# A change to a kernel

A Trainium2 kernel in Tile. Each change is traced through the code before it is run; then its result is given, and at the end why.

## The inputs

From the reference program:

~~~python
D_MODEL = 1024
BATCH = 1
SEQ = 512
DEPTH = 1
GRID_W = 64
CTX_LEN = 256
NA_HEADS = 8
NA_HEAD_DIM = 64
NA_WIN_ROWS = 8
NA_WIN_COLS = 16
GDN_HEADS = 4
GDN_HEAD_DIM = 128
GDN_CONV = 5
GDN_CHUNK = 64
D_FF = 2816
N_MOD = 9
ROPE_THETA = 10000.0
LN_EPS = 1e-6
NORM_EPS = 1e-6
DEEPNORM_ALPHA = (2 * DEPTH) ** 0.25
DEEPNORM_BETA = (8 * DEPTH) ** -0.25
NA_W = NA_HEADS * NA_HEAD_DIM
GDN_W = GDN_HEADS * GDN_HEAD_DIM
IN_SIZES = (NA_W, NA_W, NA_W, 3 * GDN_W, GDN_W, 2 * GDN_HEADS, 2 * GDN_HEADS, D_MODEL, D_MODEL)
kernel_name = 'hybrid_natten_gdn_macaron_dit_layer'
_drawn_inputs = setup_inputs
def setup_inputs(seed: int = 0) -> dict:
    key = jax.random.key(seed)
    ks = jax.random.split(key, 22)
    f32 = jnp.float32
    def nrm(k, shape, scale=1.0):
        return jax.random.normal(k, shape, f32) * scale
    n_in = sum(IN_SIZES)
    dt = jnp.exp(jax.random.uniform(ks[14], (DEPTH, 2, GDN_HEADS), f32, math.log(1e-3), math.log(1e-1)))
    return {
        'x': nrm(ks[0], (BATCH, SEQ, D_MODEL)),
        'c': nrm(ks[1], (BATCH, D_MODEL)),
        'ctx': nrm(ks[2], (BATCH, CTX_LEN, D_MODEL)),
        'c_ctx': nrm(ks[3], (D_MODEL,)),
        'w_ada': nrm(ks[4], (DEPTH, D_MODEL, N_MOD * D_MODEL), 0.5 * D_MODEL ** -0.5),
        'b_ada': nrm(ks[5], (DEPTH, N_MOD * D_MODEL), 0.02),
        'ln_g': 1.0 + nrm(ks[6], (DEPTH, 3, D_MODEL), 0.02),
        'ln_b': nrm(ks[7], (DEPTH, 3, D_MODEL), 0.02),
        'ffn1_w_in': nrm(ks[8], (DEPTH, D_MODEL, 2 * D_FF), D_MODEL ** -0.5),
        'ffn1_w_out': nrm(ks[9], (DEPTH, D_FF, D_MODEL), DEEPNORM_BETA * D_FF ** -0.5),
        'w_in': nrm(ks[10], (DEPTH, D_MODEL, n_in), D_MODEL ** -0.5),
        'na_rpb': nrm(ks[11], (DEPTH, NA_HEADS, 2 * NA_WIN_ROWS - 1, 2 * NA_WIN_COLS - 1), 0.1),
        'gdn_conv_w': nrm(ks[12], (DEPTH, GDN_CONV, 3 * GDN_W), GDN_CONV ** -0.5),
        'gdn_a_log': jnp.log(jax.random.uniform(ks[13], (DEPTH, 2, GDN_HEADS), f32, 1.0, 16.0)),
        'gdn_dt_bias': dt + jnp.log(-jnp.expm1(-dt)),
        'gdn_norm_w': 1.0 + nrm(ks[15], (DEPTH, GDN_HEAD_DIM), 0.02),
        'w_pa': nrm(ks[16], (DEPTH, NA_W, D_MODEL), NA_W ** -0.5),
        'w_pb': nrm(ks[17], (DEPTH, GDN_W, D_MODEL), GDN_W ** -0.5),
        'w_o': nrm(ks[18], (DEPTH, D_MODEL, D_MODEL), DEEPNORM_BETA * D_MODEL ** -0.5),
        'ffn2_w_in': nrm(ks[19], (DEPTH, D_MODEL, 2 * D_FF), D_MODEL ** -0.5),
        'ffn2_w_out': nrm(ks[20], (DEPTH, D_FF, D_MODEL), DEEPNORM_BETA * D_FF ** -0.5),
    }
def setup_inputs(seed=0):
    import zlib
    import numpy as np
    out = dict(_drawn_inputs(seed))
    spreads = {}
    factors = {'ctx': 5.743,
     'c_ctx': 3.452,
     'b_ada': 7.221,
     'na_rpb': 8.0,
     'gdn_a_log': 5.941,
     'gdn_dt_bias': 3.325,
     'gdn_norm_w': 8.0}
    for name, (base, spread) in spreads.items():
        noise = np.random.default_rng([zlib.crc32(name.encode()), seed]).standard_normal(out[name].shape)
        drawn = base * np.exp(spread * noise) if base else spread * noise
        out[name] = __import__('jax').numpy.asarray(drawn.astype(out[name].dtype))
    for name, factor in factors.items():
        out[name] = (out[name] * factor).astype(out[name].dtype)
    return out
~~~

## The kernel

This version passes the check below. Parts that the changes do not touch are left out, as marked.

~~~python
from contextlib import nullcontext
import math
from contextlib import ExitStack
import numpy as np
import concourse.bass as bass
import concourse.tile as tile
from concourse import mybir
F32 = mybir.dt.float32
F32R = mybir.dt.float32r
AF = mybir.ActivationFunctionType
ALU = mybir.AluOpType
AX = mybir.AxisListType.X
PSUM = bass.MemoryType.PSUM
DRAM = bass.MemoryType.DRAM
P = 128
D = 1024
KT = D // P
NX = 512
NCT = 256
NF = 22
HF = NF // 2
EPS = 1e-6
ALPHA = 2.0 ** 0.25
NEG = -1.0e30
NA_C0 = (0, 8, 24, 32)
FWD_CH = (0, 1, 2, 3, 4, 5)
BWD_CH = (1, 0, 5, 4, 3, 2)
MSTR = P * P + P
C_MF = 0
C_MB = 128
C_U = 256
C_L = 384
C_SL = 512
C_SF = 640
C_N = 768
SEC = {"qa": 0, "ka": 512, "va": 1024, "q": 1536, "k": 2048, "v": 2560, "z": 3072, "ab": 3584, "ga": 3600, "gb": 4624}
def _win_index():
    tiles, idx = [], {}
    for name, n in (("k", 4), ("v", 4), ("q", 4), ("va", 4), ("ka", 4), ("qa", 4), ("z", 4), ("ga", 8), ("gb", 8)):
        for m in range(n):
            idx[(name, m)] = len(tiles)
            tiles.append(SEC[name] + m * P)
    return tiles, idx
WIN_COLS, WIN_IDX = _win_index()
def body(ctx, tc, I, out, dbg=None):
    nc = tc.nc
    V, S, G, T = nc.vector, nc.scalar, nc.gpsimd, nc.tensor
    dbg = dbg or {}
    def pool(name, side="left", space=None):
        kw = dict(name=name, bufs=1, reuse_waits="tile")
        if space is not None:
            kw["space"] = space
        else:
            kw["side"] = side
        g = tc.tile_pool(**kw)
        st = ExitStack()
        p = st.enter_context(g)
        return p, st.close
    uid = [0]
    def tl(p, shape, tag, bufs=1, dt=F32):
        uid[0] += 1
        return p.tile(list(shape), dt, name=f"{tag}_{uid[0]}", tag=tag, bufs=bufs)
    def tt(e, o, a, b, op):
        e.tensor_tensor(o, a, b, op)
# ... lines 65 to 68 left out
    ident_t = tl(cp, [P, P], "ident")
    ident = ident_t[:]
    one_row = tl(cp, [1, P], "one_row")
    G.memset(one_row[:], 1.0)
# ... lines 73 to 76 left out
    bcol = tl(cp, [P, 72], "bcol")
    colx = tl(cp, [P, 72], "colx")
    colc = tl(cp, [P, 72], "colc")
    marks = {}
    def rsqrt_eps(sp, src, n, scale=None, eng=G):
        ve = tl(sp, [P, n], f"ve{n}", 4)
        if scale is None:
            marks["ve"] = eng.tensor_scalar(ve[:], src, EPS, None, op0=ALU.add).ins
        else:
            G.tensor_scalar(ve[:], src, scale, EPS, op0=ALU.mult, op1=ALU.add)
        rs = tl(sp, [P, n], f"rs{n}", 4)
        G.tensor_tensor(rs[:], ve[:], mhalf[:, 0:n], ALU.pow)
        return rs
    def ln_stats(sp, src):
        st = tl(sp, [P, 2, 6], "bst", 4)
        V.bn_stats(st[:, 0, :], src[:, 0:512])
        V.bn_stats(st[:, 1, :], src[:, 512:1024])
        mv = tl(sp, [P, 2], "bmv", 4)
        V.bn_aggr(mv[:], st[:])
        return mv, rsqrt_eps(sp, mv[:, 1:2], 1, eng=V)
    def ln_norm(sp, dst, src, act=False, eng=V):
        mv, rs = ln_stats(sp, src)
        if act:
            nb = tl(sp, [P, 1], "nb", 4)
            marks["nb"] = V.tensor_scalar(nb[:], mv[:, 0:1], rs[:, 0:1], -1.0, op0=ALU.mult, op1=ALU.mult).ins
            marks["y"] = S.activation(dst, src[:], AF.Identity, bias=nb[:, 0:1], scale=rs[:, 0:1]).ins
        else:
            eng.tensor_scalar(dst, src[:], mv[:, 0:1], rs[:, 0:1], op0=ALU.subtract, op1=ALU.mult)
    def split(src, hi, lo, behind=()):
        with tc.issue_after(behind[0]) if behind and behind[0] else nullcontext():
            S.copy(hi, src)
        with tc.issue_after(behind[1]) if behind else nullcontext():
            V.tensor_tensor(lo, src, hi.bitcast(F32), ALU.subtract)
    def to_u(tp, pp, xn, uh, ul, c0, scale, shift, tag="u32", behind=()):
        u32 = tl(tp, [P, KT, P], tag)
        for hb in range(2):
            ps = tl(pp, [P, 4, P], "ps", 8)
            for q in range(4):
                k = hb * 4 + q
                T.transpose(ps[:, q, :], xn[:, k * P:(k + 1) * P], ident)
            for q in range(4):
                k = hb * 4 + q
                S.activation(u32[:, k, :], ps[:, q, :], AF.Identity, bias=shift[:, k:k + 1], scale=scale[:, k:k + 1])
            ks = slice(hb * 4, hb * 4 + 4)
            split(u32[:, ks], uh[:, ks, c0:c0 + P], ul[:, ks, c0:c0 + P], behind)
        return u32
    class Stream:
        def __init__(self, wp, srcs, bufs, ahead):
            self.wp, self.srcs, self.bufs, self.ahead = wp, list(srcs), bufs, ahead
            self.q, self.i, self.extra, self.raw, self.behind = [], 0, {}, None, {}
        def fill(self, n):
            while len(self.q) < n and self.i < len(self.srcs):
                src, p, bufs, rp, rb = self.srcs[self.i], self.wp, self.bufs, self.wp, self.bufs
                if isinstance(src, tuple):
# ... lines 131 to 134 left out
                c = src.shape[-1]
                raw = self.raw() if self.raw else tl(rp, [P, D], "wr", rb)
                nc.sync.dma_start(raw[:, 0:c], src)
                hi = tl(p, [P, D], "wh", bufs, F32R)
                lo = tl(p, [P, D], "wl", bufs, F32R)
                split(raw[:, 0:c], hi[:, 0:c], lo[:, 0:c], self.behind.get(self.i, ()))
                self.q.append((hi, lo))
                self.i += 1
        def get(self, ahead=None):
            self.fill((self.ahead if ahead is None else ahead) + 1)
            return self.q.pop(0)
    def mm3(ps, wh, wl, uh, ul, nk=KT):
        for k in range(nk):
            mm3k(ps, wh, wl, uh, ul, k, nk)
    def mm3k(ps, wh, wl, uh, ul, k, nk=KT):
        a, b = wh[:, k * P:k * P + P], wl[:, k * P:k * P + P]
        T.matmul(ps, a, uh[:, k, :], start=(k == 0), stop=False)
        T.matmul(ps, a, ul[:, k, :], start=False, stop=False)
        marks["mm"] = T.matmul(ps, b, uh[:, k, :], start=False, stop=(k == nk - 1)).ins
    def down(pp, ws, hs, ntt, kl, pre=(), between=None, after=None, pieces=0, post=(), n=None):
        banks = [[tl(pp, [P, 512], "ps", 8) for _ in range(2)] for _ in range(ntt)]
        done = [0] * ntt
        def one(i, t, wh, wl, cols=((0, 0, 512), (1, 0, 512)), first=None, last=None):
            hh, hl = hs[i]
            if first is None:
                first, last = done[t] == 0, done[t] == nk - 1
                done[t] += 1
            sl = slice(t * P, (t + 1) * P)
            for j, (a, b) in enumerate(((hh, wh), (hh, wl), (hl, wh))):
                for d, c0, c1 in cols:
                    T.matmul(banks[t][d][:, c0:c1], a[:, sl], b[:, d * 512 + c0:d * 512 + c1], start=first and j == 0, stop=last and j == 2)
        nk = n or len(hs)
        n = nk - len(pre) - len(post)
        for j, (i, w) in enumerate(list(pre) + [(i, None) for i in range(n - kl)]):
            w = w or ws.get()
            for t in range(ntt):
                one(i, t, *w)
            if between:
                between(j)
        tail = list(post)
        if kl:
            ws.fill(kl)
            tail = [(i, ws.get(0)) for i in range(n - kl, n)] + tail
        if tail:
            for t in range(ntt):
                if pieces and t == ntt - 1:
                    n = 1024 // pieces
                    for c in range(0, 1024, n):
                        for j, (i, w) in enumerate(tail):
                            one(i, t, *w, ((c // 512, c % 512, c % 512 + n),), False, j == len(tail) - 1)
                    continue
                for j, (i, w) in enumerate(tail):
                    one(i, t, *w)
                    if after:
                        after(t, j, banks[t])
        return banks, tail
    def to_row(sp, pp, cols, row):
        ps = tl(pp, [8, P], "ps", 8)
        T.transpose(ps[:], cols, ident)
        t = tl(sp, [P, D], "adap")[0:8, 0:P]
        S.activation(t, ps[:], AF.Copy, scale=0.5)
        nc.sync.dma_start(row, t)
    def bcast_row(dst, row):
        nc.sync.dma_start(dst[:], row.rearrange("k p -> (k p)")[None].broadcast_to([P, D]))
    def load_ln(p, i):
        g = tl(p, [P, D], "lng")
        b = tl(p, [P, D], "lnb")
        nc.sync.dma_start(g[:], I["ln_g"][i:i + 1, :].broadcast_to([P, D]))
        nc.sync.dma_start(b[:], I["ln_b"][i:i + 1, :].broadcast_to([P, D]))
        return g, b
    def post_ln(sp, t, g, b):
        mv, rs = ln_stats(sp, t)
        V.scalar_tensor_tensor(t[:], t[:], mv[:, 0:1], g[:], op0=ALU.subtract, op1=ALU.mult)
        marks["x2"] = V.scalar_tensor_tensor(t[:], t[:], rs[:, 0:1], b[:], op0=ALU.mult, op1=ALU.add).ins
    def ffn_unit(tp, pp, A, B, uh, ul, n, hh, hl):
        pa = tl(pp, [P, n], "ps", 8)
        pb = tl(pp, [P, n], "ps", 8)
        mm3(pa[:], A[0], A[1], uh, ul)
        mm3(pb[:], B[0], B[1], uh, ul)
        glu(tp, pa, pb, n, hh, hl)
    gated_by = [None]
    def glu(tp, pa, pb, n, hh, hl):
        s = tl(tp, [P, NX], "fs", 2)
        S.activation(s[:, 0:n], pa[:], AF.Silu)
        gated_by[0] = V.tensor_tensor(s[:, 0:n], s[:, 0:n], pb[:], ALU.mult).ins
        split(s[:, 0:n], hh[:, 0:n], hl[:, 0:n])
    def dot_cols(tp, raw, crow, col, c):
        pr = tl(tp, [P, D], "adap")
        V.scalar_tensor_tensor(pr[:], raw[:], 1.0, crow, op0=ALU.mult, op1=ALU.mult, accum_out=col[:, c:c + 1])
    def spread_crow(pp, r, w):
        ps = [tl(pp, [P, 512], "ps", PSB[0]) for _ in range(2)]
        for d in range(2):
            T.matmul(ps[d][:], one_row[:], r[0:1, w, d * 512:(d + 1) * 512], start=True, stop=True)
        for d in range(2):
            S.activation(r[:, w, d * 512:(d + 1) * 512], ps[d][:], AF.Silu)
    def ada_gen(tps, raw_of, crow):
        for sec in range(2, 9):
            which = [(0, colx)] + ([(1, colc)] if sec < 5 else [])
            sl = slice(sec * 8, sec * 8 + 8)
            for k in range(KT):
                raw = raw_of[0]()
                nc.sync.dma_start(raw[:], I["w_adaT"][sec * KT + k])
                for w, col in which:
                    dot_cols(tps[0], raw, crow[:, w], col, sec * 8 + k)
                if k < KT - 1:
                    yield
            for w, col in which:
                V.scalar_tensor_tensor(col[:, sl], col[:, sl], float(sec % 3 == 1), bcol[:, sl], op0=ALU.add, op1=ALU.add)
                if (w, sec) in gates:
                    rows_due.append((w, sec))
            yield
    def secs(col, s):
        return col[:, s * 8:s * 8 + 8]
    wp, close_wp = pool("w")
    WB = 2
    wx, close_wx = pool("w1x")
    cr, close_cr = pool("cr1")
    crow = tl(cr, [P, 2, D], "crow")
    N1 = 8
    N2 = NF - N1
    CX = 384
    L0, L1, K0, K1 = slice(0, CX), slice(CX, 2 * CX), slice(0, 4), slice(4, 8)
    up, close_up = pool("u1")
    tl(up, [P, 16], "gap")
    uh = tl(up, [P, KT, 2 * CX], "uh", 1, F32R)
    ul = tl(up, [P, KT, 2 * CX], "ul", 1, F32R)
    tl(up, [P, 48], "gap2")
    row_tile = lambda dt: tl(up, [P, 2, CX], "ur", 14, dt)
    ur = dict((k, row_tile(F32)) for j in range(4) for k in (j, j + 4))
    uxh, uxl = uh[:, :, 0:NX], ul[:, :, 0:NX]
    uch, ucl = uh[:, :, NX:], ul[:, :, NX:]
    tp, close_tp = pool("t1")
    hxp, close_hxp = pool("hx1", "right")
    st0, close_st0 = pool("st0", "right")
    raws = [0]
    def raw1():
        raws[0] += 1
        k = raws[0] % 5
        return tl(tp, [P, D], "wr") if k == 0 else tl(tp, [P, D], "ra", 2) if k > 2 else tl(wp, [P, D], "wr", WB)
    def rows(w, ks):
        return [w[k * P:(k + 1) * P, :] for k in ks]
    def tok_src(kind, t):
        return I["x" if kind == "x" else "ctx"][t * P:(t + 1) * P, :]
    xn = {"x": [], "c": []}
    def modulate_k(pp, kind, k):
        w, col, c0, n = (0, colx, 0, NX) if kind == "x" else (1, colc, NX, NCT)
        for sec in range(2):
            raw = raw1()
            nc.sync.dma_start(raw[:], I["w_adaT"][sec * KT + k])
            dot_cols(tp, raw, crow[:, w], col, sec * 8 + k)
        for sec in range(2):
            s = sec * 8 + k
            V.scalar_tensor_tensor(col[:, s:s + 1], col[:, s:s + 1], float(sec), bcol[:, s:s + 1], op0=ALU.add, op1=ALU.add)
        ps = tl(pp, [P, n], "ps", PSB[0])
        for t, x_t in enumerate(xn[kind]):
            T.transpose(ps[:, t * P:(t + 1) * P], x_t[:, k * P:(k + 1) * P], ident)
        u32 = ur[k][:].rearrange("p a n -> p (a n)")[:, c0:c0 + n]
        S.activation(u32, ps[:], AF.Identity, bias=col[:, k:k + 1], scale=col[:, 8 + k:9 + k])
        split(u32, uh[:, k, c0:c0 + n], ul[:, k, c0:c0 + n])
    def order1():
        t = lambda fs: [I["up1"][2 * f + j] for f in fs for j in range(2)]
        dn = lambda a, b: rows(I["dn1"], range(a, b))
        o = t(range(F0, N1)) + t(range(N1)) + dn(0, N1) + dn(0, N1 - 2)
        return [(w, "x") if j % 3 == 1 else w for j, w in enumerate(o)]
    def h_x():
        h = tl(hxp, [P, 2, NX], "hx", N1, F32R)
        return h[:, 0], h[:, 1]
    def h_c():
        h = tl(hcp, [P, 2, NCT], "hc", N1, F32R)
        return h[:, 0], h[:, 1]
    F0, KC, KL1, KL2 = 3, 2, 6, 6
    ADA2 = (2, 2, 2, 2, 3, 3, 3, 4, 4, 4, 4, 4, 5, 0)
    PSB = [2]
    pp0, close_pp0 = pool("pp0", space=PSUM)
    nc.scalar.dma_start(crow[0:1], I["c_row"])
    for t in range(4):
        x_t = tl(st0, [P, D], f"x{t}")[:]
        (nc.scalar if t % 2 else nc.sync).dma_start(x_t, tok_src("x", t))
        xn["x"].append(x_t)
    nc.scalar.dma_start(ident, I["ident"])
    spread_crow(pp0, crow, 0)
    for x_t in xn["x"]:
        ln_norm(tp, x_t, x_t, act=True)
    nc.sync.dma_start(bcol[:], I["b_col"])
    w0, acc0 = [], []
    raw0 = [tl(tp, [P, 3, 512], "s")[:].rearrange("p a n -> p (a n)")[:, 0:D], tl(hxp, [P, 2, NX], "hx", N1, F32R)[:].rearrange("p a n -> p (a n)").bitcast(F32)]
    def start_f(f):
        for j in range(2):
            raw = raw0[j]
            nc.sync.dma_start(raw, I["up1"][2 * f + j])
            if 2 * f + j < 3:
                hi, lo = [(tl(wp, [P, D], n, WB, F32R) if 2 * f + j < 2 else tl(wx, [P, D], n, 1, F32R))[:] for n in ("wh", "wl")]
            else:
                hi, lo = [tl(hxp, [P, 2, NX], "hx", N1, F32R)[:].rearrange("p a n -> p (a n)") for _ in range(2)]
            split(raw, hi, lo)
            w0.append((hi, lo))
            acc0.append(tl(pp0, [P, NX], "acc", 2 * F0))
    def start_mm(i, k):
        (wh, wl), ps, sl = w0[i], acc0[i][:], slice(k * P, (k + 1) * P)
        T.matmul(ps, wh[:, sl], uxh[:, k, :], start=(k == 0), stop=False)
        T.matmul(ps, wh[:, sl], uxl[:, k, :], start=False, stop=False)
        T.matmul(ps, wl[:, sl], uxh[:, k, :], start=False, stop=(k == KT - 1))
    for k in range(KT):
        modulate_k(pp0, "x", k)
        if k < F0:
            start_f(k)
        for i in range(len(w0)):
            for kk in range(0 if k < F0 and i >= 2 * k else k, k + 1):
                start_mm(i, kk)
    hx, hc = [], []
    for f in range(F0):
        hx.append(h_x())
        glu(tp, acc0[2 * f], acc0[2 * f + 1], NX, *hx[-1])
    close_pp0()
    PSB[0] = 8
    pp, close_pp = pool("pp1", space=PSUM)
    ws = Stream(wp, order1(), WB, 1)
    ws.raw = raw1
    ws.extra["x"] = (wx, 1, None, 0)
    spread_crow(pp, crow, 1)
    for t in range(2):
        raw = raw1()
        nc.sync.dma_start(raw[:], tok_src("c", t))
        xn["c"].append(tl(st0, [P, D], f"x{t}")[:])
        ln_norm(tp, xn["c"][t], raw, act=True)
    gates = {k: tl(dp, [8, P], "gate")[:] for k in ((0, 2), (1, 2), (0, 5), (0, 8))}
    ada_tp, ada_raw, rows_due = [tp], [raw1], []
    ada = ada_gen(ada_tp, ada_raw, crow)
    def ada_step(n=1):
        for _ in range(n):
            next(ada, None)
    def rows_out(pp):
        while rows_due:
            w, sec = rows_due.pop(0)
            to_row(ada_tp[0], pp, secs((colx, colc)[w], sec), gates[(w, sec)])
    for f in range(F0, N1):
        hx.append(h_x())
        ffn_unit(tp, pp, ws.get(), ws.get(), uxh, uxl, NX, *hx[-1])
        for k in range(KC * (f - F0), min(KC * (f - F0 + 1), KT)):
            modulate_k(pp, "c", k)
        if f < F0 + 2:
            ada_step()
    trow = {}
    def sums(k):
        a, b, c, d = ur[k][:, 0], ur[k][:, 1], ur[k + 4][:, 0], ur[k + 4][:, 1]
        for o, i0, i1 in ((a, b, a), (b, d, b), (d, d, a), (c, c, d)):
            V.tensor_tensor(o, i0, i1, ALU.subtract)
        split(b, uh[:, k, L1], ul[:, k, L1])
        for i, t in ((5, a), (6, d), (4, c)):
            trow[i, k] = r = row_tile(F32R)
            split(t, r[:, 0], r[:, 1])
    close_st0()
    hcp, close_hcp = pool("hc1", "right")
    for f in range(N1):
        hc.append(h_c())
        ffn_unit(tp, pp, ws.get(), ws.get(), uch, ucl, NCT, *hc[-1])
        ada_step(f < 6)
    rows_out(pp)
    accd = tl(dp, [6, P, D], "accd")
    def t_sums(j):
        if j < 4:
            sums(j)
        ada_step()
    class Seven:
        def __init__(self, f):
            self.f, self.w = f, {}
            self.ra, self.rb = tl(tp, [P, D], "ra", 2), tl(wp, [P, D], "wr", WB)
            nc.sync.dma_start(self.ra[:], I["up1"][2 * f])
            nc.sync.dma_start(self.rb[:], I["up1"][2 * f + 1])
        def keep(self, src, hi, lo, ns):
            split(src, hi, lo)
            for j, n in enumerate(ns):
                c = slice(512 * j, 512 * j + 512)
                self.w[n] = hi[:, c], lo[:, c]
        def prep_a(self):
            self.keep(self.ra[:], tl(wx, [P, D], "wh", 1, F32R)[:], tl(wx, [P, D], "wl", 1, F32R)[:], (1, 2))
        def prep_s(self):
            s, rb = sraw[0], self.rb
            V.tensor_tensor(s[:, 0:512], rb[:, 0:512], rb[:, 512:], ALU.add)
            V.tensor_tensor(s[:, 512:D], s[:, 0:512], self.ra[:, 0:512], ALU.subtract)
            self.keep(s[:, 0:D], tl(wp, [P, D], "wh", WB, F32R)[:], tl(wp, [P, D], "wl", WB, F32R)[:], (5, 6))
        def prep_3(self):
            s = sraw[0]
            V.tensor_tensor(s[:, D:], self.ra[:, 512:], s[:, 512:D], ALU.subtract)
            self.keep(s[:, D:], tl(tp, [P, 512], "fs", 2, F32R)[:], tl(tp, [P, 512], "fs", 2, F32R)[:], (3,))
        def prep_b(self):
            ra, rb = self.ra, self.rb
            V.tensor_tensor(rb[:, 0:512], ra[:, 0:512], rb[:, 0:512], ALU.subtract)
            self.keep(rb[:], tl(wp, [P, D], "wh", WB, F32R)[:], tl(wp, [P, D], "wl", WB, F32R)[:], (7, 4))
        def product(self, i):
            ps = tl(pp, [P, CX], "ps", 8)
            wh, wl = self.w[i]
            for k, (mh, ml) in enumerate(moved[i]):
                a, b = wh[:, k * P:(k + 1) * P], wl[:, k * P:(k + 1) * P]
                T.matmul(ps[:], a, mh, start=k == 0, stop=False)
                T.matmul(ps[:], a, ml, start=False, stop=False)
                T.matmul(ps[:], b, mh, start=False, stop=k == 3)
            return ps[:]
        def run(self, r):
# ... lines 434 to 444 left out
            V.tensor_tensor(c12, c21, c22, ALU.add)
            if r:
                r.prep_s()
            V.tensor_tensor(c12, c12, self.product(3), ALU.add)
            S.activation(c1[:], c1[:], AF.Silu)
            if r:
                r.prep_3()
            V.tensor_tensor(c21, c21, self.product(7), ALU.add)
            V.tensor_tensor(c22, c21, c22, ALU.add)
            V.tensor_tensor(c21, c21, self.product(4), ALU.add)
            V.tensor_tensor(c1[:], c1[:], c2[:], ALU.mult)
            nc.gpsimd.dma_start(hd[self.f - N1].rearrange("p (a n) -> p a n", a=2), c1[:])
            if r:
                r.prep_b()
    sraw = [tl(tp, [P, 3, 512], "s")[:].rearrange("p a n -> p (a n)")]
    for kind, n, hs in (("x", 4, hx), ("c", 2, hc)):
        g = [tl(tp, [P, 512], "fs", 2) for _ in range(2)]
        row = gates[(kind == "c", 2)].rearrange("k p -> (k p)")[None]
        for d in range(2):
            nc.sync.dma_start(g[d][:], row[:, d * 512:(d + 1) * 512].broadcast_to([P, 512]))
        banks, tail = down(pp, ws, hs, n, 2 if kind == "x" else 0, tail if kind == "c" else (), between=t_sums if kind == "x" else None)
        if kind == "c":
            fs = [Seven(N1), Seven(N1 + 1)]
            fs[0].prep_a()
            fs[0].prep_s()
        for t in range(n):
            xr = tl(hxp, [P, 2, NX], "hx", N1, F32R)[:].rearrange("p a n -> p (a n)").bitcast(F32)
            nc.sync.dma_start(xr, tok_src(kind, t))
            tmp = tl(tp, [P, D], "adap")
            for d in range(2):
                sl = slice(d * 512, (d + 1) * 512)
                V.tensor_tensor(tmp[:, sl], banks[t][d][:], g[d][:], ALU.mult)
                V.scalar_tensor_tensor(xr[:, sl], xr[:, sl], ALPHA, tmp[:, sl], op0=ALU.mult, op1=ALU.add)
            nc.gpsimd.dma_start(accd[t + 4 * (kind == "c")], xr)
    close_hcp()
    close_hxp()
    NHX = 9
# ... lines 482 to 484 left out
    parts = [[row_tile(F32) for _ in range(2)], [tl(sgp, [P, 2, CX], f"c{i}") for i in range(2)]]
    whole = {n: (uh[:, ks, ns], ul[:, ks, ns]) for n, ks, ns in ((1, K0, L0), (2, K1, L0), (3, K1, L1), (7, K0, L1))}
    moved = {i: [(whole[i][0][:, k], whole[i][1][:, k]) if i in whole else (trow[i, k][:, 0], trow[i, k][:, 1]) for k in range(4)] for i in range(1, 8)}
    raws2 = [0]
    def raw2():
        raws2[0] += 1
        return tl(tp, [P, D], "wr") if raws2[0] % 2 else tl(sgp, [P, D], "wr")
    ada_raw[0] = raw2
    fs[0].prep_3()
    fs[0].prep_b()
    for f in range(N2):
        fs[f].run(fs[f + 1] if f + 1 < N2 else None)
        if f + 2 < N2:
            fs.append(Seven(N1 + f + 2))
        ada_step(ADA2[f])
    for _ in ada:
        pass
    rows_out(pp)
    close_sg()
    close_tp()
    close_up()
    close_cr()
    accp, close_accp = pool("acc1")
    accx = [tl(accp, [P, D], f"ax{t}") for t in range(4)]
    for t in range(4):
        nc.gpsimd.dma_start(accx[t][:], accd[t])
    hcp, close_hcp = pool("hc1")
    lp, close_lp = pool("l1")
    gx = tl(lp, [P, D], "g")
    bcast_row(gx, gates[(0, 2)])
    x1d = tl(dp, [4, P, D], "x1d")
    def evac1(p, banks, acc, out, g):
        for d in range(2):
            sl = slice(d * 512, (d + 1) * 512)
            h = tl(p, [P, 512], "h1", 2)
            V.tensor_tensor(h[:], banks[d][:], g[:, sl], ALU.mult)
            V.tensor_tensor(out[:, sl], h[:], acc[:, sl], ALU.add)
    def finish1(p, kind, t, h):
        post_ln(p, h, lng, lnb)
        if f"x1{kind}" in dbg:
            nc.sync.dma_start(dbg[f"x1{kind}"][t * P:(t + 1) * P, :], h[:])
        y = tl(p, [P, D], "y1", 2)
        ln_norm(p, y[:], h, act=True)
        if kind == "x":
            nc.scalar.dma_start(x1d[t], h[:])
        return y
    def u2(p, pp, kind, t, y):
        uh, ul, col = (uxh, uxl, colx) if kind == "x" else (uch, ucl, colc)
        to_u(p, pp, y, uh, ul, t * P, secs(col, 4), secs(col, 3))
    wp2, close_wp2 = pool("w1b")
    NT = 4
# ... lines 536 to 539 left out
    ws.extra = {"x": (wx, 1, wp, WB), "tail": (wp2, NT, wp, WB)}
    hx, hc = [], []
    def h_load(t, src):
        nc.sync.dma_start(t[:, 1].bitcast(F32), src)
        split(t[:, 1].bitcast(F32), t[:, 0], t[:, 1])
        return t[:, 0], t[:, 1]
    def h_split(n):
        while len(hx) < min(n, N2):
            hx.append(h_load(tl(hxp, [P, 2, NX], "hx", NHX, F32R), hd[len(hx), :, 0:NX]))
    def h_split_c(n):
        while len(hc) < min(n, N2):
            hc.append(h_load(tl(hcp, [P, 2, NCT], "hc", N2, F32R), hd[len(hc), :, NX:]))
    def h_next(j):
        h_split(j + 7)
        h_split_c(2 * j + 2)
    h_split(4)
    bx, tail = down(pp, ws, hx, 4, KL1, between=h_next, n=N2)
    h_split_c(N2)
    close_hxp()
    ux, close_ux = pool("u2x", "right")
    uc, close_uc = pool("u2c", "right")
    fc, close_fc = pool("fc", "right")
    uxh = tl(ux, [P, KT, NX], "uxh", 1, F32R)
    uxl = tl(ux, [P, KT, NX], "uxl", 1, F32R)
    uch = tl(uc, [P, KT, NCT], "uch", 1, F32R)
    ucl = tl(uc, [P, KT, NCT], "ucl", 1, F32R)
    tl(uc, [P, 16], "gap")
    lng, lnb = load_ln(fc, 0)
    for t in range(4):
        evac1(lp, bx[t], accx[t], accx[t], gx)
    gc = tl(lp, [P, D], "g")
    bcast_row(gc, gates[(1, 2)])
    x1c = [tl(fc, [P, D], f"x1c{t}") for t in range(2)]
    for t in range(2):
        nc.gpsimd.dma_start(x1c[t][:], accd[4 + t])
    def between(j):
        if j in FIN1:
            t = FIN1.index(j)
            u2(fc, pp, "x", t, finish1(fc, "x", t, accx[t]))
    def after(t, j, banks):
        if j == NT - 1:
            evac1(lp, banks, x1c[t], x1c[t], gc)
    FIN1 = (0, 2, 5, 8)
    down(pp, ws, hc, 2, 0, tail[:-NT], between, after, post=tail[-NT:], n=N2)
    order = [("z", m) for m in range(4)]
    for h in range(4):
        order += [("ab", 0)] * (h == 2) + [("q", h), ("k", h), ("v", h), ("ka", h), ("va", h)]
    FILLS = [(n, 0) for n in ("qa", "ka", "va")] + [(n, m) for m in range(8) for n in ("ga", "gb")]
    FILLS += [(n, m) for m in range(1, 4) for n in ("qa", "ka", "va")]
    order += FILLS
    order += [(n, m) for n in ("pb", "pa") for m in range(8)]
    src = [I["wab"] if n == "ab" else I["w" + n][m] if n in ("pa", "pb") else I["win"][WIN_IDX[(n, m)]] for n, m in order]
    ws2 = Stream(wp, [(w, "a") if j < 24 and j % 3 == 2 else w for j, w in enumerate(src)], WB, 2)
    ws2.fill(2)
    close_wp2()
    close_lp()
    close_hcp()
    close_accp()
    close_wx()
    pm, PMB = pp, ["ps", 8]
    kcd = tl(dp, [4, P, NCT], "kcd")
    vcd = tl(dp, [4, P, 2, P], "vcd")
    obd = tl(dp, [4, P, NX], "obd")
    zd, qad, kad, vad = [tl(dp, [4, P, NX], n) for n in ("zd", "qad", "kad", "vad")]
    gcd = tl(dp, [48, P], "gcd")[:]
    gad = tl(dp, [8, P, NX], "gad")
    gbd = tl(dp, [8, P, NX], "gbd")
    ws = ws2
    names = iter(order)
    def win_w(name, m):
        assert next(names) == (name, m)
        return ws.get()
    def win_x(w, halves=1):
        px = tl(pm, [P, NX], *PMB)
        n = NX // halves
        for i in range(halves):
            mm3(px[:, i * n:(i + 1) * n], w[0], w[1], uxh[:, :, i * n:(i + 1) * n], uxl[:, :, i * n:(i + 1) * n])
        return px
    def win_c(w):
        pc = tl(pm, [P, NCT], *PMB)
        mm3(pc[:], w[0], w[1], uch, ucl)
        return pc
    def fill_spill(p, name, m, dst, parts=1):
# ... lines 623 to 629 left out
        if name == "qa":
            S.activation(t[:].rearrange("p (b r c) -> p r b c", b=4, c=16), px[:].rearrange("p (r b c) -> p r b c", b=4, c=16), AF.Copy, scale=0.125)
        elif name in ("ka", "va"):
            S.copy(t[:], px[:])
        else:
            S.activation(t[:], px[:], AF.Tanh, scale=0.5)
        if name == "z":
            V.scalar_tensor_tensor(t[:], t[:], 1.0, px[:], op0=ALU.add, op1=ALU.mult)
# ... lines 638 to 667 left out
    NR = 3
# ... lines 669 to 672 left out
    def decay():
# ... lines 674 to 680 left out
        ps = tl(pg, [P, 2, 6, 16], "pg", 5)
        for d, ch in enumerate((FWD_CH, BWD_CH)):
            for s in range(6):
                T.transpose(ps[:, d, s, :], abT[0:16, ch[s] * P:(ch[s] + 1) * P], ident[0:16, 0:16])
        ta = tl(ga_, [P, 2, 6, 4], "ta")
        for d in range(2):
            S.activation(beta[:, d], ps[:, d, :, 8 + 4 * d:12 + 4 * d], AF.Exp, scale=-1.0)
            V.tensor_tensor(ta[:, d], ps[:, d, :, 4 * d:4 * d + 4], dtb[:, None, 4 * d:4 * d + 4].to_broadcast([P, 6, 4]), ALU.add)
        V.tensor_scalar(beta[:], beta[:], 1.0, None, op0=ALU.add)
# ... lines 690 to 713 left out
        ps = tl(pg, [P, 2, 24], "pg", 5)
# ... lines 715 to 717 left out
        pt = tl(pg, [48, P], "pg", 5)
        T.transpose(pt[:], gcum[:].rearrange("p d s h -> p (d s h)"), ident)
        row = tl(ga_, [48, P], "row")
        S.copy(row[:], pt[:])
        nc.sync.dma_start(gcd, row[:])
        ps = tl(pg, [P, 2, 24], "pg", 5)
# ... lines 724 to 731 left out
    def conv(px, pc, j):
        C = tl(ga_, [P, 772], "convc", 2)
        R = convr[cvn[0] % NR]
# ... lines 735 to 744 left out
    def to_tok(C, lo, n):
        ps = tl(pg, [P, n, P], "pg", 5)
        for t in range(n):
            T.transpose(ps[:, t, :], C[:, lo + t * P:lo + (t + 1) * P], ident)
        return ps
    def l2n(ps, dst, n):
        sq = tl(ga_, [P, 4, P], "sq", 2)
        S.activation(sq[:, 0:n], ps[:], AF.Square)
        ss = tl(ga_, [P, 4], "ss", 2)
        V.tensor_reduce(ss[:, 0:n], sq[:, 0:n], AX, ALU.add)
        rs = rsqrt_eps(ga_, ss[:, 0:n], n)
        V.tensor_tensor(dst, ps[:], rs[:, :, None].to_broadcast([P, n, P]), ALU.mult)
    def rot(kn, dst):
        t1 = tl(ga_, [P, 4, P], "t1")
        t2 = tl(ga_, [P, 4, P], "t2")
        V.tensor_tensor(t1[:], kn[:], rope[:, 0], ALU.mult)
        kv = kn[:].rearrange("p t (a h f) -> p (t a) h f", a=2, h=2)
        sv = rope[:, 1].rearrange("p t (a h f) -> p (t a) h f", a=2, h=2)
        tv = t2[:].rearrange("p t (a h f) -> p (t a) h f", a=2, h=2)
        V.tensor_tensor(tv[:, :, 0], kv[:, :, 1], sv[:, :, 0], ALU.mult)
        V.tensor_tensor(tv[:, :, 1], kv[:, :, 0], sv[:, :, 1], ALU.mult)
        G.tensor_tensor(dst, t1[:], t2[:], ALU.add)
    def unit_k(h):
        w = win_w("k", h)
        C = conv(win_x(w), win_c(w), 4 + h)
        yield
        ps = to_tok(C, 0, 2)
        l2n(ps, ktok[h][:, 0:2], 2)
        ps = to_tok(C, 260, 4)
# ... lines 774 to 782 left out
    def unit_v(h):
        w = win_w("v", h)
        C = conv(win_x(w), win_c(w), 8 + h)
        yield
        for c0, lo, n in ((0, 0, 2), (2, 260, 4)):
            ps = to_tok(C, lo, n)
            S.copy(vtok[h][:, c0:c0 + n], ps[:])
    def unit_q(h):
        C = conv(win_x(win_w("q", h)), None, h)
        yield
        ps = to_tok(C, 260, 4)
        kn = tl(ga_, [P, 4, P], "kn", 2)
        l2n(ps, kn[:], 4)
        rot(kn, kn[:])
        yield
        ps = tl(pg, [P, 4, P], "pg", 5)
        for t in range(4):
            T.transpose(ps[:, t, :], kn[:, t, :], ident)
        S.activation(qT[h][:], ps[:], AF.Copy, scale=128.0 ** -0.5)
    def unit_kc(m):
        pc = win_c(win_w("ka", m))
        c = tl(ga_, [P, NCT], "vsc", 2)
        S.copy(c[:], pc[:])
        nc.sync.dma_start(kcd[m], c[:])
        yield
    def unit_vc(m):
        pc = win_c(win_w("va", m))
        c = tl(ga_, [P, NCT], "vsc", 2)
        S.copy(c[:], pc[:])
        yield
        ps = tl(pg, [P, 2, P], "pg", 5)
        for q in range(2):
            T.transpose(ps[:, q, :], c[:, q * P:(q + 1) * P], ident)
        t = tl(ga_, [P, 2, P], "vcs")
        V.tensor_copy(t[:], ps[:])
        nc.sync.dma_start(vcd[m], t[:])
    ys = []
    for m in range(4):
        for _ in fill_spill(ga_, "z", m, zd):
# ... lines 822 to 854 left out
    RATE = {"g": (2, 3.9, 0.7), "i": (1.5, 0, 0), "s": (0.7, 0.9, 0.5)}
    NBT, NAT, NT6, NTT = 8, 8, 1, 2
    last = [None]
    def mm(*a, **k):
        last[0] = T.matmul(*a, **k).ins
    def mt(*a):
        last[0] = T.transpose(*a).ins
    def fill_steps():
        dst = {"qa": qad, "ka": kad, "va": vad, "ga": gad, "gb": gbd}
        for n, m in FILLS:
            for _ in fill_spill(spool[0], n, m, dst[n], FS):
                done[0] += 1
                yield
    fills, due = fill_steps(), [0.0]
    def turn(kind, i):
        due[0] += RATE[kind][i]
        while due[0] >= 1:
            due[0] -= 1
            with tc.issue_after(last[0]):
                next(fills, None)
    def mats_of(s):
        return [(0, FWD_CH[s], 0), (0, FWD_CH[s], 1), (1, BWD_CH[s], 0), (1, BWD_CH[s], 1)]
# ... lines 877 to 920 left out
    def base_inverse(bd, rd):
        L = tl(gb_, [P, 32, 32], "L")
# ... lines 923 to 949 left out
    def inverse(bi, st, rd, Bts):
# ... lines 951 to 966 left out
        py = tl(pgq, [P, 4, 32], "pi", 2)
# ... lines 968 to 972 left out
        Y = tl(gq, [P, 4, 32], "Y2", 2)
# ... lines 974 to 992 left out
        py = tl(pgq, [P, 4, 64], "pi", 2)
# ... lines 994 to 1009 left out
    def bc4(t, s, p):
        return t[:, :, s, 2 * p:2 * p + 2, None].to_broadcast([P, 2, 2, P])
    def v4(t):
        return t.rearrange("p (d i) c -> p d i c", d=2)
# ... lines 1014 to 1088 left out
    def grams(bi):
        bd = tl(dp, [16 * MSTR], f"bd{bi}")[:]
        rds[bi] = tl(dp, [64, 1024], f"rd{bi}")[:]
        for j in (0, 2, 1, 3) if bi == 0 else range(4):
            res[(bi, j)] = gram(j % 2, 2 * bi + j // 2, bd, 2 * (j % 2) + j // 2)
        return base_inverse(bd, rds[bi])
    def step(gen, n=8):
        for _ in range(n):
            next(gen, None)
    def inv_of(bi, st):
        inv[(bi, 2 * st)], inv[(bi, 2 * st + 1)] = inverse(bi, st, rds[bi], [res[(bi, 2 * st + p)][0] for p in range(2)])
    def scan_of(bi, j):
        p = j % 2
        Sst[p] = scan_step(p, 2 * bi + j // 2, inv[(bi, j)], res[(bi, j)][1], Sst[p])
    for _ in range(N0 * FS):
# ... lines 1104 to 1169 left out
    def att_values(w):
        wf = w[:].rearrange("p b r c -> p b (r c)")
        vw = tl(na_, [P, 4, 2, P], "vw", 2)
        for hb in range(2):
            ps = tl(pg, [P, 4, P], "pt", 2)
            for q in range(4):
                b, kt = hb * 2 + q // 2, q % 2
                T.transpose(ps[:, q, :], wf[:, b, kt * P:(kt + 1) * P], ident)
            V.tensor_copy(vw[:, hb * 2:hb * 2 + 2].rearrange("p b k c -> p (b k) c"), ps[:])
        return vw
# ... lines 1180 to 1237 left out
    def gated(name, gd, m, oh, ol):
        wh, wl = win_w(name, m)
        gt = tl(np_, [P, NX], "gt", 2)
        nc.sync.dma_start(gt[:], gd[m])
        ps = tl(pm, [P, NX], *PMB)
        mm3(ps[:], wh, wl, oh, ol, 4)
        return gt, ps
    pbs = iter(range(8))
    SLOTS = ((1, 0), (1, 1), (1, 3), (2, 1), (2, 3), (3, 0), (3, 2), (3, 3))
    def between(m, b, scores):
        if m == 3:
            wso.fill(b + 1)
        if (m, b) in SLOTS:
            with tc.issue_after(scores):
                j = next(pbs)
                gt, ps = gated("pb", gbd, j, obh, obl)
                V.scalar_tensor_tensor(yb[:, j], gt[:], 1.0, ps[:], op0=ALU.add, op1=ALU.mult)
# ... lines 1255 to 1273 left out
    NH = 4
# ... lines 1275 to 1281 left out
        gt, ps = gated("pa", gad, m, oah, oal)
# ... lines 1283 to 1287 left out
    pp, close_pp = pool("pp3", space=PSUM)
# ... lines 1289 to 1314 left out
    def u3(t, y):
        u32s[t] = to_u(lp if t < 3 else lp2, pp, y, uxh, uxl, t * P, secs(colx, 7), secs(colx, 6),
                       behind=(None, norms[3]["ve"]) if t == 2 else ())
# ... lines 1318 to 1327 left out
        for sl, a, b in us:
# ... lines 1329 to 1331 left out
    def after(t, j, banks):
        if j == KT - 1:
            ys.append(finish2(t, banks))
            norms.append(dict(marks))
        if t > 1 and j == JU:
            u3(t - 2, ys[t - 2])
    JU, FU = 2, (1, 3)
# ... lines 1339 to 1348 left out
    hs = []
# ... lines 1350 to 1354 left out
    def h2(p, n):
        hs.append((tl(p, [P, NX], "hh", n, F32R), tl(p, [P, NX], "hl", n, F32R)))
        return hs[-1]
# ... lines 1358 to 1360 left out
        sl = slice(256 * i, 256 * i + 256)
# ... lines 1362 to 1373 left out
    tp, close_tp = pool("t2")
    sw, close_sw = pool("sw")
    def blocks(f):
# ... lines 1377 to 1380 left out
        s, sl, sh = [tl(sw, [P, 3, 512], n, b, d) for n, b, d in (("s", 1, F32), ("sl", 2, F32R), ("sh", 2, F32R))]
# ... lines 1382 to 1391 left out
        S_ = lambda j: (sh[:, j], sl[:, j])
        H_ = lambda h, l, j: (h[:, 512 * j:512 * j + 512], l[:, 512 * j:512 * j + 512])
# ... lines 1394 to 1397 left out
    def product(w, i, ps):
        (wh, wl), (uh, ul) = w[i], moved[i]
        for k in range(4):
            a, b = wh[:, k * P:(k + 1) * P], wl[:, k * P:(k + 1) * P]
            T.matmul(ps[:], a, uh[:, k], start=k == 0, stop=False)
            T.matmul(ps[:], a, ul[:, k], start=False, stop=False)
            T.matmul(ps[:], b, uh[:, k], start=False, stop=k == 3)
    hc = [tl(h2a, [P, NX], "hr", 2)[:] for _ in range(2)]
    def seven(w):
        sn = tl(tp, [P, 4, 256], "sn", 2)
        def made(i):
            ps = tl(pp, [P, 256], "ps", 8)
            product(w, i, ps)
            return ps[:]
# ... lines 1412 to 1425 left out
    def whole():
        if not hc:
            c = tl(wb, [P, D], "wh" if len(hs) // 2 % 2 else "wl", 4)
            hc.extend((c[:, 0:NX], c[:, NX:]))
        hs.append(hc.pop(0))
        return hs[-1]
    def plain(f):
        w = []
        for j, (rp, rn, p, n) in enumerate(((wp, "wr", wp, ("wh", "wl")), (sw, "rb", sw, ("bh", "bl")))):
            raw = tl(rp, [P, D], rn, 2)
            nc.sync.dma_start(raw[:], I["up2"][2 * f + j])
            w.append([tl(p, [P, D], x, 2, F32R) for x in n])
            split(raw[:], *[x[:] for x in w[-1]])
        return w
    def eight(w):
        pa, pb = tl(pp, [P, NX], "ps", 8), tl(pp, [P, NX], "ps", 8)
        mm3(pa[:], *w[0], uxh, uxl)
        mm3(pb[:], *w[1], uxh, uxl)
        s = tl(tp, [P, 2 * NX], "sn", 2)
        S.activation(s[:, 0:NX], pa[:], AF.Silu)
        V.tensor_tensor(whole(), s[:, 0:NX], pb[:], ALU.mult)
# ... lines 1447 to 1467 left out
    def between(j):
        for h in raw[2 * j:2 * j + 2]:
            split(h, *[t[:] for t in h2(hd, 13)])
    PIECES = 2
    banks, _ = down(pp, ws, hs, 4, KL2, between=between, pieces=PIECES, n=NF)
# ... lines 1473 to 1503 left out
def _consts():
    i = np.arange(P)
    c = np.zeros((P, C_N), np.float32)
    c[:, C_U:C_U + P] = i[:, None] <= i[None, :]
    c[:, C_L:C_L + P] = i[:, None] >= i[None, :]
    c[:, C_MF:C_MF + P] = np.where(i[:, None] <= i[None, :], 0.0, NEG)
    c[:, C_MB:C_MB + P] = np.where(i[:, None] >= i[None, :], 0.0, NEG)
    c[P - 1, C_SL:C_SL + P] = 1.0
    c[0, C_SF:C_SF + P] = 1.0
    return c
def _rope():
    f = (10000.0 ** (-np.arange(32, dtype=np.float32) / np.float32(32))).astype(np.float32)
    t = np.arange(NX)
    pos = np.stack([t // 64, t % 64], -1).astype(np.float32)
    ang = (pos[:, :, None] * f).astype(np.float32)
    cos, sin = np.cos(ang), np.sin(ang)
    C = np.stack([cos, cos], 2).reshape(NX, P)
    Sg = np.stack([-sin, sin], 2).reshape(NX, P)
    r = np.stack([C, Sg]).astype(np.float32)
    return np.ascontiguousarray(r.reshape(2, 4, P, P).transpose(2, 0, 1, 3))
def _mtiles(w):
    K, N = w.shape
    return w.reshape(K // P, P, N // P, P).transpose(2, 1, 0, 3).reshape(N // P, P, K)
def _na_bias(rpb):
    h = rpb.shape[0]
    o = np.full((3, P, h, 8, 32), np.float32(NEG), np.float32)
    rq, cq = np.arange(P) // 16, np.arange(P) % 16
    for ty, b in enumerate((0, 1, 3)):
        w = 16 * b + cq
        st = np.clip(w - 8, 0, 48)
        for p in range(P):
            js = np.arange(st[p], st[p] + 16)
            o[ty, p][:, :, js - NA_C0[b]] = rpb[:, 7 - rq[p]:15 - rq[p], :][:, :, js - w[p] + 15]
    return o.reshape(3, P, h, 256)
# ... lines 1538 to 1556 left out
    cols = np.concatenate([np.arange(c, c + P) for c in WIN_COLS])
# ... lines 1558 to 1570 left out
def kernel(**inputs):
# ... lines 1572 to 1575 left out
    for name, a in layout(inputs).items():
        arrays[f"in_{name}_dram"] = a
        I[name] = nc.dram_tensor(f"in_{name}_dram", a.shape, mybir.dt.from_np(a.dtype), kind="ExternalInput").ap()
    out = nc.dram_tensor("out_0_dram", (NX, D), F32, kind="ExternalOutput").ap()
# ... lines 1580 to 1585 left out
~~~

## The check

Each version is built for the chip and then run in the instruction-level simulator with its race detector on. The run must end, and the outputs must be finite and agree with the reference within bounds. A version can fail by a data race, a semaphore race, a deadlock, NaN or inf, wrong values, a read of memory that it has not written, or a refusal by the build. The simulator fills memory that was never written with NaN and refuses most reads of bytes that still belong to an earlier tile. Tile gives a tile its slot at its first write; tiles of one tag take their slots in the order in which the code first writes them, while other ready work may be reordered; a deadlock over slots is found when the kernel is built.

## Change 1, to the kernel above

~~~diff
--- before.py
+++ after.py
@@ -188,12 +188,10 @@
                     if after:
                         after(t, j, banks[t])
         return banks, tail
-    def to_row(sp, pp, cols, row):
-        ps = tl(pp, [8, P], "ps", 8)
-        T.transpose(ps[:], cols, ident)
-        t = tl(sp, [P, D], "adap")[0:8, 0:P]
-        S.activation(t, ps[:], AF.Copy, scale=0.5)
-        nc.sync.dma_start(row, t)
+    def to_row(sp, cols, row):
+        t = tl(sp, [P, KT], "row")
+        S.activation(t[:], cols, AF.Copy, scale=0.5)
+        nc.sync.dma_start(row.rearrange("k p -> p k"), t[:])
     def bcast_row(dst, row):
         nc.sync.dma_start(dst[:], row.rearrange("k p -> (k p)")[None].broadcast_to([P, D]))
     def load_ln(p, i):
@@ -241,7 +239,7 @@
             for w, col in which:
                 V.scalar_tensor_tensor(col[:, sl], col[:, sl], float(sec % 3 == 1), bcol[:, sl], op0=ALU.add, op1=ALU.add)
                 if (w, sec) in gates:
-                    rows_due.append((w, sec))
+                    to_row(tps[0], col[:, sl], gates[(w, sec)])
             yield
     def secs(col, s):
         return col[:, s * 8:s * 8 + 8]
@@ -303,7 +301,8 @@
         h = tl(hcp, [P, 2, NCT], "hc", N1, F32R)
         return h[:, 0], h[:, 1]
     F0, KC, KL1, KL2 = 3, 2, 6, 6
-    ADA2 = (2, 2, 2, 2, 3, 3, 3, 4, 4, 4, 4, 4, 5, 0)
+    ADA2 = (2,) * 13 + (0,)
+    ADA3 = (3, 3, 3, 2, 2, 2, 2, 2)
     PSB = [2]
     pp0, close_pp0 = pool("pp0", space=PSUM)
     nc.scalar.dma_start(crow[0:1], I["c_row"])
@@ -358,22 +357,17 @@
         xn["c"].append(tl(st0, [P, D], f"x{t}")[:])
         ln_norm(tp, xn["c"][t], raw, act=True)
     gates = {k: tl(dp, [8, P], "gate")[:] for k in ((0, 2), (1, 2), (0, 5), (0, 8))}
-    ada_tp, ada_raw, rows_due = [tp], [raw1], []
+    ada_tp, ada_raw = [tp], [raw1]
     ada = ada_gen(ada_tp, ada_raw, crow)
     def ada_step(n=1):
         for _ in range(n):
             next(ada, None)
-    def rows_out(pp):
-        while rows_due:
-            w, sec = rows_due.pop(0)
-            to_row(ada_tp[0], pp, secs((colx, colc)[w], sec), gates[(w, sec)])
     for f in range(F0, N1):
         hx.append(h_x())
         ffn_unit(tp, pp, ws.get(), ws.get(), uxh, uxl, NX, *hx[-1])
         for k in range(KC * (f - F0), min(KC * (f - F0 + 1), KT)):
             modulate_k(pp, "c", k)
-        if f < F0 + 2:
-            ada_step()
+    ada_step()
     trow = {}
     def sums(k):
         a, b, c, d = ur[k][:, 0], ur[k][:, 1], ur[k + 4][:, 0], ur[k + 4][:, 1]
@@ -388,13 +382,14 @@
     for f in range(N1):
         hc.append(h_c())
         ffn_unit(tp, pp, ws.get(), ws.get(), uch, ucl, NCT, *hc[-1])
-        ada_step(f < 6)
-    rows_out(pp)
+        ada_step(1 - f % 2)
     accd = tl(dp, [6, P, D], "accd")
     def t_sums(j):
         if j < 4:
             sums(j)
         ada_step()
+        if j == 3:
+            load_g(0)
     class Seven:
         def __init__(self, f):
             self.f, self.w = f, {}
@@ -457,11 +452,15 @@
             if r:
                 r.prep_b()
     sraw = [tl(tp, [P, 3, 512], "s")[:].rearrange("p a n -> p (a n)")]
-    for kind, n, hs in (("x", 4, hx), ("c", 2, hc)):
-        g = [tl(tp, [P, 512], "fs", 2) for _ in range(2)]
-        row = gates[(kind == "c", 2)].rearrange("k p -> (k p)")[None]
+    g = []
+    def load_g(w):
+        g[:] = [tl(tp, [P, 512], "fs", 2) for _ in range(2)]
+        row = gates[(w, 2)].rearrange("k p -> (k p)")[None]
         for d in range(2):
             nc.sync.dma_start(g[d][:], row[:, d * 512:(d + 1) * 512].broadcast_to([P, 512]))
+    for kind, n, hs in (("x", 4, hx), ("c", 2, hc)):
+        if kind == "c":
+            load_g(1)
         banks, tail = down(pp, ws, hs, n, 2 if kind == "x" else 0, tail if kind == "c" else (), between=t_sums if kind == "x" else None)
         if kind == "c":
             fs = [Seven(N1), Seven(N1 + 1)]
@@ -497,13 +496,9 @@
         if f + 2 < N2:
             fs.append(Seven(N1 + f + 2))
         ada_step(ADA2[f])
-    for _ in ada:
-        pass
-    rows_out(pp)
     close_sg()
     close_tp()
     close_up()
-    close_cr()
     accp, close_accp = pool("acc1")
     accx = [tl(accp, [P, D], f"ax{t}") for t in range(4)]
     for t in range(4):
@@ -552,9 +547,15 @@
     def h_next(j):
         h_split(j + 7)
         h_split_c(2 * j + 2)
+        ada_step(ADA3[j])
+    ad, close_ad = pool("ada1")
+    ada_tp[0], ada_raw[0] = ad, lambda: tl(ad, [P, D], "wr", 2)
     h_split(4)
     bx, tail = down(pp, ws, hx, 4, KL1, between=h_next, n=N2)
     h_split_c(N2)
+    for _ in ada:
+        pass
+    close_ad()
     close_hxp()
     ux, close_ux = pool("u2x", "right")
     uc, close_uc = pool("u2c", "right")
@@ -595,6 +596,7 @@
     close_lp()
     close_hcp()
     close_accp()
+    close_cr()
     close_wx()
     pm, PMB = pp, ["ps", 8]
     kcd = tl(dp, [4, P, NCT], "kcd")
~~~

### Trace

**Step 1, hunks in order.**
- `to_row`: the PSUM tile, the transpose and the `"adap"` slice go. A `[P, KT]` tile of tag `"row"` appears, and the DMA writes `row.rearrange("k p -> p k")`.
- `ada_gen`: calls `to_row(tps[0], col[:, sl], ...)` at the end of a section.
- `ADA2` becomes 13 twos and a 0. `ADA3` is new with 8 entries.
- `rows_due` and `rows_out` go. now: one `ada_step` follows the x ffn loop in place of the two inside it.
- hc loop: `ada_step(1 - f % 2)`. `t_sums` calls `load_g(0)` at j == 3.
- `g` becomes a list filled in place by `load_g`, using tag `"fs"`.
- The drain of `ada` and `close_cr()` leave the end of the Seven phase.
- `h_next` steps `ada` by `ADA3[j]`. Pool `"ada1"` opens with `"wr"` (2), `"adap"` and `"row"`. The drain and `close_ad` come after the down product.
- `close_cr()` moves between `close_accp()` and `close_wx()`.

**Step 2, does the new row hold the same numbers?** The old path transposed `cols` [128, 8] to [8, 128] and halved it, so gate[k, p] = 0.5·col[p, k]. The new path halves [128, 8] into `t`, and t[p, k] goes to row element (k, p). Destination pattern: 128 steps of 1, then 8 steps of 128. Source: 128 partitions by 8 contiguous floats. Both have 1024 elements in the same order, each destination named once. The partition is dim 0 on the SBUF side. The last DRAM dim is strided; the Trainium skill's DMA page says such a pattern lowers to one descriptor per element. With 128 outermost it uses 16 engines, about 64 descriptors each, far below 65,535. The ACT operands are fp32 SBUF on both sides, so `S.activation(t[:], cols, AF.Copy, scale=0.5)` is legal.

**Step 3, are the section counts right?** Each section yields 7 times for k = 0..6 and once at its end: 8. Sections 2 to 8 give 56 steps. New schedule: 1 after the x loop; hc loop f = 0, 2, 4, 6 gives 4, total 5. The x down has nk = 8, kl = 2, so `between` runs for j = 0..5: steps 6, 7, 8, 9, 10, 11. Step 8 falls at j = 2, where section 2 is finished and both (0,2) and (1,2) are written. At j = 3 step 9 runs, then `load_g(0)`. The write therefore stands before the read in code, and Tile draws the dependency through the DRAM tile. `load_g(1)` comes later still.

**Step 4, the rest of the steps.** The Seven loop has N2 = 14 trips: `ADA2` sums to 26, reaching 37. Then `down(..., hx, 4, KL1, ...)` has n − kl = 14 − 6 = 8 trips, j = 0..7, so `ADA3[7]` is its last index. Its sum is 9 + 10 = 19, reaching 56. `for _ in ada: pass` picks up whatever remains. Consumers: `u2` reads sections 3 and 4, finished at steps 16 and 24. Sections 6 and 7 (steps 40, 48) and gates 5 and 8 (steps 32, 56) are used after the drain. No column is read early.

**Step 5, does the generator touch a closed pool?** It looks up `tps[0]` and `raw_of[0]` at each step. At step 37 it is suspended in section 6 after its fifth k; pr and raw of that trip are already consumed. `close_tp` and `close_sg` follow, and no `ada_step` comes before `ada_tp[0], ada_raw[0] = ad, lambda: ...`. `h_split(4)` does not step it. `crow` is carried over, and its pool stays open.

**Step 6, pool order.** Left stack after `close_up`: w, w1x, cr1. Then acc1, hc1, l1, w1b and ada1. The lines near `NT` are left out; `hxp` closes after `ad`. `close_ad` pops the newest printed left pool; later w1b, l1, hc1, acc1, cr1 and w1x pop in reverse order.

**Step 7, `g` and the `"fs"` slots.** Could the x evacuation see an empty or wrong `g`? `g[:] = [...]` fills it at j = 3, inside `down`, before `g[d][:]` is read. `load_g` is defined before that loop starts. The last earlier `"fs"` users are `glu` tiles of the hc loop, all consumed. The c pair is requested after the x evacuation is traced, and `prep_3` takes `"fs"` only after the c evacuation. No holder of a slot waits for a later requester.

**Step 8, `raw1` slots.** The rotation phase shifts because fewer ada steps run early. Every raw is consumed by the next `split` or `dot_cols`. The retained ones, `Seven.ra` and `Seven.rb`, fill both `"ra"` and both wp `"wr"` slots, but after the c down has called its last `ws.get()`. The next ada step uses `raw2`, which is tp `"wr"` or sgp `"wr"`. No cycle arises here.

**Step 9, could the four gates share a slot?** They carry tag `"gate"` with bufs 1. If that slot were shared, (1,2) would wait for (0,2)'s last read at `bcast_row(gx, ...)`, which lies behind the c evacuation that needs (1,2). That cycle would already exist in the passing kernel, whose writes and reads of these two have the same order, so dp (its definition is left out) cannot be bound so. The change keeps the order (0,2), (1,2), (0,5), (0,8).

**Step 10, space in the first phase.** KiB: w 24, w1x 8, cr 8, u1 24 + 24 + 42, t1 26, hx 32, st0 16: 204, or 208,896 bytes. Gaps 256, statistics about 768 when padded, printed constants 1,888, the small `mhalf` about 32: 211,840. `"row"` adds 32, giving 211,872 against about 212,800. It fits by about 900 bytes on the printed allocations.

**Step 11, space in the second phase.** With ada1: w 24, w1x 8, cr 8, acc 16, hc 28, l1 8, w1b 32, ada1 12, hx 36 is 172 KiB. After `close_hxp`: left 124, right u2x 32, u2c 16, fc 28, so 200 KiB = 204,800. Constants 1,920, gap 64 and statistics 768 make 207,552, leaving about 5,200. Both fit as printed.

**Step 12, overlap and engines.** ada1 is dead before u2x is opened; Tile waits on reused bytes, and that includes the old u1/t1 bytes below ada1. `"row"` has one buffer, so the (1,2) activation waits for the (0,2) DMA, which depends only on that earlier activation. The removed transpose no longer takes a `"ps"` slot.

**Step 13, forecast.** No fault has been followed to its end. The riskiest new access is the element-strided DRAM store of the gate followed by its broadcast read; it is closed by `if j == 3: load_g(0)` standing after step 8, and by the per-element lowering rule. Remaining doubt is a builder check on strided stores and the thin SBUF margin with lines left out. The version should pass.

Verdict before the run: it passes the check (chance of passing: 81 in 100).

### Result

The version passed the check. It also gave the right result on a Trainium2 chip.

## Why change 1 passed

A near version produced NaN or inf:

~~~text
NonfiniteError: gate_130_560 has 65536 nan elements, 100%
~~~

From that version to this one:

~~~diff
--- before.py
+++ after.py
@@ -389,4 +389,6 @@
             sums(j)
         ada_step()
+        if j == 3:
+            load_g(0)
     class Seven:
         def __init__(self, f):
@@ -451,9 +453,13 @@
                 r.prep_b()
     sraw = [tl(tp, [P, 3, 512], "s")[:].rearrange("p a n -> p (a n)")]
-    for kind, n, hs in (("x", 4, hx), ("c", 2, hc)):
-        g = [tl(tp, [P, 512], "fs", 2) for _ in range(2)]
-        row = gates[(kind == "c", 2)].rearrange("k p -> (k p)")[None]
+    g = []
+    def load_g(w):
+        g[:] = [tl(tp, [P, 512], "fs", 2) for _ in range(2)]
+        row = gates[(w, 2)].rearrange("k p -> (k p)")[None]
         for d in range(2):
             nc.sync.dma_start(g[d][:], row[:, d * 512:(d + 1) * 512].broadcast_to([P, 512]))
+    for kind, n, hs in (("x", 4, hx), ("c", 2, hc)):
+        if kind == "c":
+            load_g(1)
         banks, tail = down(pp, ws, hs, n, 2 if kind == "x" else 0, tail if kind == "c" else (), between=t_sums if kind == "x" else None)
         if kind == "c":
~~~

The easiest place to break is the first read of the gate row `gates[(0, 2)]` from DRAM. `ada_gen` writes it only at the eighth step of section 2. One step follows the x loop and `ada_step(1 - f % 2)` adds four over eight trips, so five are done when the x pass begins. `t_sums(0)`, `t_sums(1)` and `t_sums(2)` add steps six to eight, and the eighth calls `to_row` for (0, 2) and (1, 2). `if j == 3: load_g(0)` therefore stands after the write, and Tile can order the load behind it. The evacuation reads `g[d]` only after `down` returns.

The near version built `g` and issued its DMAs at the head of the loop, before `down`, after five steps. No earlier write existed to depend on. The message names a `gate` tile with 65536 NaN elements, 100%: 128 × 512, exactly one `broadcast_to([P, 512])` read. The message prints no instruction; the source is likely the half-row load of `gates[(0, 2)]`. `load_g(1)` runs after all x steps, so (1, 2) is safe too.

The rule comes from the check and the message: an fp32 DRAM tile that was never written, such as `gate` here, reads as NaN. What the near version does on a chip was not run.

The trace in hindsight. Step 3 decided it: five steps before the x pass, the eighth at j = 2, the load at j = 3. The recount agrees, as do 11, 37 and 56 steps and the space sums 211,872 and 207,552.

Step 8 is false in "Every raw is consumed by the next `split` or `dot_cols`": the two context raws go to `ln_norm(tp, xn["c"][t], raw, act=True)`. They are still released, so its conclusion stands.

Step 9 rested on the unseen definition of `dp`, and the space sums on printed allocations only. The result settles both doubts, and that the strided gate store builds and gives the right values on the chip.

To carry over. When a DRAM row is produced by a generator stepped across loops and its steps are thinned, count the steps reached at each load of that row and check that the finishing step is traced before the load.
